# Retention value projection reworked to cover two heads per pass, with 512-wide weights and shared value tiles

A Trainium2 kernel in Tile, reviewed for correctness before it was run.

## The reference

~~~python
import jax, jax.numpy as jnp
from jax import lax
import numpy as np
D_MODEL = 1024
BATCH = 1
SEQ = 512
DEPTH = 1
RET_HEADS = 4
RET_DK = 128
RET_DV = 256
RET_CHUNK = 128
SWA_HEADS = 8
SWA_KV_HEADS = 2
SWA_DH = 64
WINDOW = 128
D_FF = 4 * D_MODEL
EPS = 1e-6
RET_QK = RET_HEADS * RET_DK
RET_V = RET_HEADS * RET_DV
SWA_Q = SWA_HEADS * SWA_DH
SWA_KV = SWA_KV_HEADS * SWA_DH
IN_SPLITS = (RET_QK, RET_QK, RET_V, RET_V, SWA_Q, SWA_KV, SWA_KV, D_MODEL, D_MODEL)
D_IN = sum(IN_SPLITS)
SPLIT_IDX = tuple(int(i) for i in np.cumsum(IN_SPLITS)[:-1])
kernel_name = "hybrid_retention_swa_sinks_block"
def rmsnorm(x, g):
    xf = x.astype(jnp.float32)
    y = xf * lax.rsqrt(jnp.mean(xf * xf, axis=-1, keepdims=True) + EPS)
    return (y * g.astype(jnp.float32)).astype(x.dtype)
def retention_chunkwise(q, k, v):
    B, T, H, dk = q.shape
    dv = v.shape[-1]
    C = RET_CHUNK
    N = T // C
    f32 = jnp.float32
    log_gamma = jnp.log(1.0 - jnp.exp2(-5.0 - jnp.arange(H, dtype=f32)))
    q = q.astype(f32).reshape(B, N, C, H, dk)
    k = k.astype(f32).reshape(B, N, C, H, dk) * (dk ** -0.5)
    v = v.astype(f32).reshape(B, N, C, H, dv)
    pos = jnp.arange(C, dtype=f32)
    diff = pos[:, None] - pos[None, :]
    causal = diff >= 0
    decay = jnp.where(causal[None], jnp.exp(log_gamma[:, None, None] * jnp.where(causal, diff, 0.0)[None]), 0.0)
    qk = jnp.einsum('bnihd,bnjhd->bnhij', q, k) * decay[None, None]
    o_inner = jnp.einsum('bnhij,bnjhe->bnihe', qk, v)
    k_dec = k * jnp.exp(log_gamma[None, :] * (C - 1.0 - pos)[:, None])[None, None, :, :, None]
    kv = jnp.einsum('bnjhd,bnjhe->nbhde', k_dec, v)
    chunk_decay = jnp.exp(log_gamma * C)[None, :, None, None]
    def step(s, kv_n):
        return chunk_decay * s + kv_n, s
    _, s_prev = lax.scan(step, jnp.zeros((B, H, dk, dv), f32), kv)
    q_dec = q * jnp.exp(log_gamma[None, :] * (pos + 1.0)[:, None])[None, None, :, :, None]
    o_cross = jnp.einsum('bnihd,nbhde->bnihe', q_dec, s_prev)
    o = (o_inner + o_cross).reshape(B, T, H, dv)
    mu = jnp.mean(o, axis=-1, keepdims=True)
    var = jnp.mean(jnp.square(o - mu), axis=-1, keepdims=True)
    return (o - mu) * lax.rsqrt(var + EPS)
def swa_gqa_sinks(q, k, v, sinks):
    B, T, Hq, dh = q.shape
    G = k.shape[2]
    R = Hq // G
    W = WINDOW
    N = T // W
    f32 = jnp.float32
    qb = q.reshape(B, N, W, G, R, dh)
    kb = k.reshape(B, N, W, G, dh)
    vb = v.reshape(B, N, W, G, dh)
    pad = ((0, 0), (1, 0), (0, 0), (0, 0), (0, 0))
    kk = jnp.concatenate([jnp.pad(kb, pad)[:, :-1], kb], axis=2)
    vv = jnp.concatenate([jnp.pad(vb, pad)[:, :-1], vb], axis=2)
    s = jnp.einsum('bnigrd,bnjgd->bgrnij', qb, kk).astype(f32) * (dh ** -0.5)
    qpos = jnp.arange(W)[:, None] + W
    kpos = jnp.arange(2 * W)[None, :]
    dist = qpos - kpos
    valid = (dist >= 0) & (dist < W)
    blk_valid = valid[None] & ((jnp.arange(N)[:, None, None] > 0) | (kpos >= W)[None])
    slopes = jnp.exp2(-8.0 / Hq * jnp.arange(1, Hq + 1, dtype=f32)).reshape(G, R)
    s = s - slopes[None, :, :, None, None, None] * dist.astype(f32)[None, None, None, None]
    s = jnp.where(blk_valid[None, None, None], s, -jnp.inf)
    sink = sinks.astype(f32).reshape(G, R)[None, :, :, None, None, None]
    m = jnp.maximum(jnp.max(s, axis=-1, keepdims=True), sink)
    p = jnp.exp(s - m)
    p = p / (jnp.sum(p, axis=-1, keepdims=True) + jnp.exp(sink - m))
    out = jnp.einsum('bgrnij,bnjgd->bnigrd', p, vv.astype(f32))
    return out.reshape(B, T, Hq * dh)
def setup_inputs(seed: int = 0) -> dict:
    key = jax.random.key(seed)
    ks = jax.random.split(key, 13)
    f32 = jnp.float32
    def dense(k, fan_in, fan_out):
        return jax.random.normal(k, (DEPTH, fan_in, fan_out), f32) * (fan_in ** -0.5)
    def gain(k):
        return 1.0 + 0.02 * jax.random.normal(k, (DEPTH, D_MODEL), f32)
    return {
        "x": jax.random.normal(ks[0], (BATCH, SEQ, D_MODEL), f32),
        "pre_mix_norm": gain(ks[1]),
        "w_in": dense(ks[2], D_MODEL, D_IN),
        "w_ret_out": dense(ks[3], RET_V, D_MODEL),
        "w_swa_out": dense(ks[4], SWA_Q, D_MODEL),
        "w_out": dense(ks[5], D_MODEL, D_MODEL),
        "sinks": 0.5 * jax.random.normal(ks[6], (DEPTH, SWA_HEADS), f32),
        "post_mix_norm": gain(ks[7]),
        "pre_mlp_norm": gain(ks[8]),
        "w_up": dense(ks[9], D_MODEL, D_FF),
        "w_down": dense(ks[10], D_FF, D_MODEL),
        "post_mlp_norm": gain(ks[11]),
    }
def reference(x, pre_mix_norm, w_in, w_ret_out, w_swa_out, w_out, sinks, post_mix_norm, pre_mlp_norm, w_up, w_down, post_mlp_norm):
    B, T, _ = x.shape
    dt = x.dtype
    for l in range(DEPTH):
        h = rmsnorm(x, pre_mix_norm[l])
        proj = h @ w_in[l]
        q_r, k_r, v_r, g_r, q_s, k_s, v_s, gate_r, gate_s = jnp.split(proj, SPLIT_IDX, axis=-1)
        ret = retention_chunkwise(q_r.reshape(B, T, RET_HEADS, RET_DK),
                                  k_r.reshape(B, T, RET_HEADS, RET_DK),
                                  v_r.reshape(B, T, RET_HEADS, RET_DV)).reshape(B, T, RET_V)
        ret = (jax.nn.silu(g_r.astype(jnp.float32)) * ret).astype(dt)
        y_r = ret @ w_ret_out[l]
        swa = swa_gqa_sinks(q_s.reshape(B, T, SWA_HEADS, SWA_DH),
                            k_s.reshape(B, T, SWA_KV_HEADS, SWA_DH),
                            v_s.reshape(B, T, SWA_KV_HEADS, SWA_DH),
                            sinks[l]).astype(dt)
        y_s = swa @ w_swa_out[l]
        merged = jax.nn.sigmoid(gate_r) * y_r + jax.nn.sigmoid(gate_s) * y_s
        x = x + rmsnorm(merged @ w_out[l], post_mix_norm[l])
        h = rmsnorm(x, pre_mlp_norm[l])
        u = jnp.square(jax.nn.relu(h @ w_up[l]))
        x = x + rmsnorm(u @ w_down[l], post_mlp_norm[l])
    return x
_drawn_inputs = setup_inputs
def setup_inputs(seed=0):
    import zlib
    import numpy as np
    out = dict(_drawn_inputs(seed))
    spreads = {}
    factors = {'post_mix_norm': 10.402, 'pre_mlp_norm': 44.528, 'post_mlp_norm': 58.345}
    for name, (base, spread) in spreads.items():
        noise = np.random.default_rng([zlib.crc32(name.encode()), seed]).standard_normal(out[name].shape)
        drawn = base * np.exp(spread * noise) if base else spread * noise
        out[name] = __import__('jax').numpy.asarray(drawn.astype(out[name].dtype))
    for name, factor in factors.items():
        out[name] = (out[name] * factor).astype(out[name].dtype)
    return out
~~~

## The kernel before

This version passed the check below.

~~~python
from contextlib import ExitStack
import numpy as np
import concourse.bass as bass
import concourse.tile as tile
from concourse import mybir
from concourse.masks import make_identity
from concourse._compat import with_exitstack
F32 = mybir.dt.float32
F32R = mybir.dt.float32r
AF = mybir.ActivationFunctionType
ALU = mybir.AluOpType
PSUM = bass.MemoryType.PSUM
P = 128
D_MODEL = 1024
SEQ = 512
NT = SEQ // P
KD = D_MODEL // P
RET_HEADS = 4
RET_DK = 128
RET_DV = 256
SWA_HEADS = 8
SWA_KV = 2
SWA_DH = 64
D_FF = 4096
EPS = 1e-6
MASKED = -1.0e30
YR_AT = {0: 0, 1: 1, 2: 2}
H2_AHEAD = 400
CHAIN_AHEAD = 400
SUMS_AHEAD = 0
WARM = 4
QS_AT = 1
C_QR, C_KR, C_VR, C_GR, C_QS, C_KS, C_GATE_R, C_GATE_S = (
    0, 512, 1024, 2048, 3072, 3584, 3840, 4864,
)
def log_gammas():
    return np.log(1.0 - np.exp2(-5.0 - np.arange(RET_HEADS, dtype=np.float64)))
def decay_table():
    pos = np.arange(P)
    t = np.where(
        pos[None, :] >= pos[:, None],
        np.exp(-log_gammas()[:, None, None] * (pos[:, None] + 1)), 0.0,
    )
    return np.ascontiguousarray((t * RET_DK**-0.5).transpose(1, 0, 2).astype(np.float32))
def chunk_table():
    pos, lg = np.arange(P)[:, None], log_gammas()[None, :]
    t = np.stack([np.exp(lg * (P - 1 - pos)) * RET_DK**-0.5, EPS * np.exp(-2 * lg * (pos + 1))], 1)
    return np.ascontiguousarray(t.astype(np.float32))
def distance_table():
    dist = (np.arange(P)[:, None] + P) - np.arange(2 * P)[None, :]
    return np.where((dist >= 0) & (dist < P), -dist, MASKED).astype(np.float32)
def f(ap):
    return ap.bitcast(F32)
@with_exitstack
def block_kernel(ctx, tc, x, pre_mix, w_in, w_ret, w_swa, w_out, sinks, post_mix,
                 pre_mlp, w_up, w_down, post_mlp, decay, chunk, dist, out):
    nc = tc.nc
    x, out = x[0], out[0]
    w_in, w_ret, w_swa, w_out, w_up, w_down = (
        w[0] for w in (w_in, w_ret, w_swa, w_out, w_up, w_down)
    )
    const = ctx.enter_context(tc.tile_pool(name="const", bufs=1))
    stream = ctx.enter_context(tc.tile_pool(name="stream", bufs=4))
    psum = ctx.enter_context(tc.tile_pool(name="psum", bufs=8, space=PSUM))
    small = ctx.enter_context(tc.tile_pool(name="small", bufs=4))
    def bank(shape, name="ps"):
        return psum.tile(shape, F32, tag="ps", name=name)
    ident = const.tile([P, P], F32, name="ident")
    make_identity(nc, ident)
    mhalf = const.tile([P, 4], F32, name="mhalf")
    nc.vector.memset(mhalf, -0.5)
    def rstd_of(sumsq, n, scale):
        ms = small.tile([P, 4], F32, name="ms")
        r = small.tile([P, 4], F32, name="rstd")
        nc.vector.tensor_scalar(ms[:, :n], sumsq, scale, EPS, op0=ALU.mult, op1=ALU.add)
        nc.gpsimd.tensor_tensor(r[:, :n], ms[:, :n], mhalf[:, :n], op=ALU.pow)
        return r
    def split(hi, lo, src):
        nc.scalar.copy(hi, src)
        nc.vector.tensor_tensor(lo, src, f(hi), op=ALU.subtract)
    def raw_tile(shape):
        return stream.tile(shape, F32, name="raw", tag="raw", bufs=2)
    def parts(src, shape):
        hi = stream.tile(shape, F32R, name="whi", tag="whi")
        lo = stream.tile(shape, F32R, name="wlo", tag="wlo")
        split(hi, lo, src)
        return hi, lo
    def load_feature_pair(w, c0):
        nk = w.shape[0] // P
        raw = raw_tile([P, nk, 256])
        nc.sync.dma_start(raw, w[:, c0 : c0 + 256].rearrange("(k p) c -> p k c", p=P))
        return [parts(raw[:, :, b * P : (b + 1) * P], [P, nk, P]) for b in range(2)]
    def load_feature_blocks(w, cols):
        nk = w.shape[0] // P
        raw = raw_tile([P, 2, nk, P])
        for b, c0 in enumerate(cols):
            nc.sync.dma_start(raw[:, b], w[:, c0 : c0 + P].rearrange("(k p) c -> p k c", p=P))
        return [parts(raw[:, b], [P, nk, P]) for b in range(len(cols))]
    def load_moving(w, r0, nr, c0, width):
        raw = raw_tile([P, nr, width])
        nc.sync.dma_start(
            raw, w[r0 * P : (r0 + nr) * P, c0 : c0 + width].rearrange("(k p) c -> p k c", p=P)
        )
        return moving_parts(raw)
    def moving_parts(raw):
        nr, width = raw.shape[1], raw.shape[2]
        h = nr // 2
        tiles = [parts(raw[:, i * h : (i + 1) * h, :], [P, h, width]) for i in range(2)]
        return [(tiles[k // h][0][:, k % h, :], tiles[k // h][1][:, k % h, :]) for k in range(nr)]
    def mm3(ps, a, b, first, last):
        (ah, al), (bh, bl) = a, b
        nc.tensor.matmul(ps, ah, bh, start=first, stop=False)
        nc.tensor.matmul(ps, ah, bl, start=False, stop=False)
        nc.tensor.matmul(ps, al, bh, start=False, stop=last)
    def wino_pool(stack, side="left"):
        return stack.enter_context(tc.tile_pool(name="wx", bufs=1, side=side))
    def wino_tokens(wx, b11, b12, b21, b22, f, dst):
        f11, f12, f21, f22 = f
        nc.vector.tensor_tensor(f11, f11, f12, op=ALU.subtract)
        split(dst[0][:, 0], dst[1][:, 0], f11)
        nc.vector.tensor_tensor(f12, f22, f12, op=ALU.subtract)
        split(dst[0][:, 2], dst[1][:, 2], f12)
        nc.vector.tensor_tensor(f22, f22, f11, op=ALU.add)
        split(dst[0][:, 1], dst[1][:, 1], f22)
        nc.vector.tensor_tensor(f21, f22, f21, op=ALU.subtract)
        split(dst[0][:, 3], dst[1][:, 3], f21)
        sums = [tuple(d[:, i] for d in dst) for i in range(4)]
        return {"11": b11, "21": b21, "22": b22, "t1": sums[0], "t2": sums[1],
                "t3": sums[2], "t4": sums[3]}
    def wino_weights(wx, w, c0):
        raw = raw_tile([P, KD, 256])
        nc.sync.dma_start(raw, w[:, c0 : c0 + 256].rearrange("(k p) c -> p k c", p=P))
        a11, a12 = raw[:, :4, :P], raw[:, 4:, :P]
        a21, a22 = raw[:, :4, P:], raw[:, 4:, P:]
        s31 = wx.tile([P, 2, 4, P], F32, name="s31")
        s24 = wx.tile([P, 2, 4, P], F32, name="s24")
        nc.vector.tensor_tensor(s31[:, 1], a21, a22, op=ALU.add)
        nc.vector.tensor_tensor(s31[:, 0], a11, a21, op=ALU.add)
        p31 = parts(s31, [P, 2, 4, P])
        p1 = parts(raw[:, :, :P], [P, KD, P])
        nc.vector.tensor_tensor(s24[:, 0], s31[:, 1], a11, op=ALU.add)
        nc.vector.tensor_tensor(s24[:, 1], s24[:, 0], a12, op=ALU.add)
        p24 = [wx.tile([P, 2, 4, P], F32R, name=f"p24{i}") for i in range(2)]
        split(p24[0], p24[1], s24)
        p22 = [wx.tile([P, 4, P], F32R, name=f"p22{i}") for i in range(2)]
        split(p22[0], p22[1], a22)
        return {
            "11": tuple(a[:, :4] for a in p1), "12": tuple(a[:, 4:] for a in p1),
            "22": tuple(p22),
            "s1": tuple(a[:, 1] for a in p31), "s3": tuple(a[:, 0] for a in p31),
            "s2": tuple(a[:, 0] for a in p24), "s4": tuple(a[:, 1] for a in p24),
        }
    def wino_pair(wx, a, b, out):
        p16 = bank([P, 2, 256], "wino")
        p57 = bank([P, 2, 256], "wino")
        p2 = bank([P, 256], "wino")
        p34 = bank([P, 2, 256], "wino")
        def product(ps, x, y):
            for k in range(4):
                mm3(
                    ps, tuple(o[:, k] for o in a[x]), tuple(o[:, k] for o in b[y]),
                    k == 0, k == 3,
                )
        pc = wx.tile([P, 256], F32, name="pc", bufs=2)
        q = wx.tile([P, 3, 256], F32, name="q")
        product(p16[:, 0], "11", "11")
        product(p16[:, 1], "s2", "t2")
        nc.scalar.copy(pc, p16[:, 0])
        nc.vector.tensor_tensor(q[:, 0], pc, p16[:, 1], op=ALU.subtract)
        product(p57[:, 0], "s1", "t1")
        product(p57[:, 1], "s3", "t3")
        nc.vector.tensor_tensor(
            q[:, 1:3], p57, q[:, 0:1].to_broadcast([P, 2, 256]), op=ALU.add
        )
        nc.vector.tensor_tensor(out[:, 3], p57[:, 0], q[:, 2], op=ALU.add)
        product(p2, "12", "21")
        nc.vector.tensor_tensor(out[:, 0], p2, pc, op=ALU.add)
        product(p34[:, 0], "s4", "22")
        product(p34[:, 1], "22", "t4")
        nc.vector.tensor_tensor(out[:, 1:3], p34, q[:, 1:3], op=ALU.add)
    hctx = ExitStack()
    hpool = hctx.enter_context(tc.tile_pool(name="hpool", bufs=1))
    hT = [hpool.tile([P, KD, SEQ], F32R, name=f"hT{i}") for i in range(2)]
    def transpose_in(dst, src_of, half):
        for kp in range(KD // 2):
            ps = bank([P, 2, 256], "tin")
            for k in range(2):
                for t in range(2):
                    kk = 2 * kp + k
                    nc.tensor.transpose(
                        ps[:, k, t * P : (t + 1) * P],
                        src_of(t)[:, kk * P : (kk + 1) * P],
                        ident,
                    )
            sl = (slice(None), slice(2 * kp, 2 * kp + 2), slice(half * 256, half * 256 + 256))
            split(dst[0][sl], dst[1][sl], ps)
    bctx = ExitStack()
    kvpool = bctx.enter_context(tc.tile_pool(name="kvpool", bufs=1))
    kv = kvpool.tile([P, NT, 256], F32, name="kv")
    v_next = [kvpool.tile([P, NT, RET_DV], F32R, name=f"v{i}", bufs=2) for i in range(2)]
    xctx = ExitStack()
    xpool = xctx.enter_context(tc.tile_pool(name="xpool", bufs=2))
    xts = [xpool.tile([P, D_MODEL], F32, name="xt", bufs=NT) for _ in range(NT)]
    g_row = xpool.tile([1, D_MODEL], F32, name="g_row", bufs=1)
    ones = xpool.tile([1, P], F32, name="ones", bufs=1)
    def load_x(t):
        nc.sync.dma_start(xts[t], x[t * P : (t + 1) * P, :])
    nc.vector.memset(ones, 1.0)
    nc.sync.dma_start(g_row, pre_mix)
    load_x(0)
    g_pre = [bank([P, 512], "g_pre") for _ in range(2)]
    for n in range(2):
        nc.tensor.matmul(
            g_pre[n], ones, g_row[:, n * 512 : (n + 1) * 512], start=True, stop=True
        )
    def norm_tokens(t):
        ss = small.tile([P, 2], F32, name="ss")
        junk = xpool.tile([P, D_MODEL], F32, name="junk", bufs=1)
        nc.scalar.activation(junk, xts[t], AF.Square, accum_out=ss[:, 0:1])
        r = rstd_of(ss[:, 0:1], 1, 1.0 / D_MODEL)
        h = xpool.tile([P, D_MODEL], F32, name="hn")
        for n in range(2):
            c = slice(n * 512, (n + 1) * 512)
            nc.vector.scalar_tensor_tensor(
                h[:, c], xts[t][:, c], r[:, 0:1], g_pre[n], op0=ALU.mult, op1=ALU.mult
            )
            ps = bank([P, 4, P], "tin")
            for k in range(4):
                kk = 4 * n + k
                nc.tensor.transpose(ps[:, k, :], h[:, kk * P : (kk + 1) * P], ident)
            sl = (slice(None), slice(4 * n, 4 * n + 4), slice(t * P, (t + 1) * P))
            split(hT[0][sl], hT[1][sl], ps)
    def hcol(k, t):
        return tuple(a[:, k, t * P : (t + 1) * P] for a in hT)
    def hrow(k):
        return tuple(a[:, k, :] for a in hT)
    def project_token_block(w, t):
        ps = bank([P, 256], "ptok")
        for k in range(KD):
            mm3(ps, hcol(k, t), w[k], k == 0, k == KD - 1)
        return ps
    def project_v(h):
        w = load_moving(w_in, 0, KD, C_VR + h * RET_DV, RET_DV)
        v = [kvpool.tile([P, NT, RET_DV], F32R, name=f"v{i}", bufs=2) for i in range(2)]
        for t in range(NT):
            split(v[0][:, t, :], v[1][:, t, :], project_token_block(w, t))
        return v
    def project_block(w):
        ps = bank([P, SEQ], "pblk")
        for k in range(KD):
            mm3(ps, (w[0][:, k, :], w[1][:, k, :]), hrow(k), k == 0, k == KD - 1)
        return ps
    def load_raw(c0):
        raw = raw_tile([P, KD, 256])
        nc.sync.dma_start(raw, w_in[:, c0 : c0 + 256].rearrange("(k p) c -> p k c", p=P))
        return raw
    raw_kv = load_raw(C_KS)
    load_x(1)
    raw_v0 = load_raw(C_VR)
    load_x(2)
    load_x(3)
    warm = bank([P, P], "warm")
    for _ in range(WARM):
        nc.tensor.matmul(warm, ident, ident, start=True, stop=True)
    def kv_block(t):
        nc.scalar.copy(kv[:, t, :], project_token_block(w_kv, t))
    def v0_block(t):
        split(v_next[0][:, t, :], v_next[1][:, t, :], project_token_block(w_v0, t))
    norm_tokens(0)
    w_kv = moving_parts(raw_kv)
    kv_block(0)
    norm_tokens(1)
    w_v0 = moving_parts(raw_v0)
    v0_block(0)
    kv_block(1)
    norm_tokens(2)
    v0_block(1)
    kv_block(2)
    norm_tokens(3)
    v0_block(2)
    kv_block(3)
    xctx.close()
    actx = ExitStack()
    apool = actx.enter_context(tc.tile_pool(name="apool", bufs=1, side="right"))
    rpool = bctx.enter_context(tc.tile_pool(name="rpool", bufs=1))
    dpool = bctx.enter_context(tc.tile_pool(name="dpool", bufs=2))
    asmall = bctx.enter_context(tc.tile_pool(name="asmall", bufs=3))
    retT = [apool.tile([P, KD, SEQ], F32R, name=f"retT{i}") for i in range(2)]
    swaT = [apool.tile([P, 4, SEQ], F32R, name=f"swaT{i}") for i in range(2)]
    dist_sb = dpool.tile([P, 2 * P], F32, name="dist_sb", bufs=1)
    nc.sync.dma_start(dist_sb, dist)
    decay_sb = dpool.tile([P, RET_HEADS, P], F32, name="decay_sb", bufs=1)
    nc.sync.dma_start(decay_sb, decay)
    chunk_sb = dpool.tile([P, 2, RET_HEADS], F32, name="chunk_sb", bufs=1)
    nc.sync.dma_start(chunk_sb, chunk)
    sink_sb = dpool.tile([P, SWA_HEADS], F32, name="sink_sb", bufs=1)
    nc.sync.dma_start(sink_sb, sinks.to_broadcast([P, SWA_HEADS]))
    def swa_queries(w):
        ps = project_block(w)
        rows = [slice(g * SWA_DH, (g + 1) * SWA_DH) for g in range(2)]
        qs2 = []
        for g in range(2):
            q2 = dpool.tile([P, SEQ], F32R, name=f"qs2{g}", bufs=1)
            nc.scalar.mul(q2[rows[g]], ps[rows[g]], SWA_DH**-0.5)
            nc.vector.scalar_tensor_tensor(
                q2[rows[1 - g]], ps[rows[g]], SWA_DH**-0.5, f(q2[rows[g]]),
                op0=ALU.mult, op1=ALU.subtract,
            )
            qs2.append(q2)
        return qs2
    def swa_scores(b, qs2):
        bias = dpool.tile([P, 2, 2 * P], F32, name="bias", bufs=2)
        m = asmall.tile([P, 2, NT], F32, name="m")
        den = asmall.tile([P, 2, NT], F32, name="den")
        sexp = asmall.tile([P, 2, NT], F32, name="sexp")
        negm = asmall.tile([P, 2, NT], F32, name="negm")
        probs = []
        for g in range(2):
            head = 2 * b + g
            nc.vector.tensor_scalar(
                bias[:, g, :], dist_sb, float(2.0 ** (-8.0 / SWA_HEADS * (head + 1))), None,
                op0=ALU.mult,
            )
            s = dpool.tile([P, NT, 2 * P], F32, name="s", tag="s")
            for bp in range(2):
                ps = bank([P, 2, 2 * P], "swa_s")
                for i in range(2):
                    blk = 2 * bp + i
                    k0 = max(blk - 1, 0) * P
                    for part in range(2):
                        nc.tensor.matmul(
                            ps[:, i, :], qs2[g][:, blk * P : (blk + 1) * P],
                            ksT[part][:, b // 2, k0 : k0 + 2 * P],
                            start=part == 0, stop=part == 1,
                        )
                for i in range(2):
                    blk = 2 * bp + i
                    lo = P if blk == 0 else 0
                    nc.vector.tensor_tensor_reduce(
                        s[:, blk, lo:], ps[:, i, : 2 * P - lo], bias[:, g, lo:], 1.0,
                        sink_sb[:, head : head + 1], ALU.add, ALU.max,
                        accum_out=m[:, g, blk : blk + 1],
                    )
            nc.vector.tensor_scalar(negm[:, g, :], m[:, g, :], -1.0, None, op0=ALU.mult)
            nc.vector.tensor_scalar(
                sexp[:, g, :], m[:, g, :], -1.0, sink_sb[:, head : head + 1],
                op0=ALU.mult, op1=ALU.add,
            )
            for blk in range(NT):
                lo = P if blk == 0 else 0
                nc.scalar.activation(
                    s[:, blk, lo:], s[:, blk, lo:], AF.Exp, bias=negm[:, g, blk : blk + 1],
                    accum_out=den[:, g, blk : blk + 1],
                )
            nc.scalar.activation(sexp[:, g, :], sexp[:, g, :], AF.Exp)
            nc.vector.tensor_add(den[:, g, :], den[:, g, :], sexp[:, g, :])
            nc.vector.reciprocal(den[:, g, :], den[:, g, :])
            for blk in range(NT):
                lo = P if blk == 0 else 0
                nc.vector.tensor_scalar(
                    s[:, blk, lo:], s[:, blk, lo:], den[:, g, blk : blk + 1], None, op0=ALU.mult
                )
            probs.append(s)
        return probs
    def swa_transpose(probs):
        out = []
        for s in probs:
            psd = bank([P, NT, P], "psd")
            psp = bank([P, NT - 1, P], "psp")
            for blk in range(NT):
                nc.tensor.transpose(psd[:, blk, :], s[:, blk, P:], ident)
            for blk in range(1, NT):
                nc.tensor.transpose(psp[:, blk - 1, :], s[:, blk, :P], ident)
            pd = dpool.tile([P, NT, P], F32, name="pd")
            pp = dpool.tile([P, NT - 1, P], F32, name="pp")
            nc.scalar.copy(pd, psd)
            nc.scalar.copy(pp, psp)
            out.append((pd, pp))
        return out
    def swa_values(b, probs_t):
        pso = bank([P, SEQ], "pso")
        c0 = P + (b // 2) * SWA_DH
        for g, (pd, pp) in enumerate(probs_t):
            rows = slice(g * SWA_DH, (g + 1) * SWA_DH)
            for blk in range(NT):
                o = pso[rows, blk * P : (blk + 1) * P]
                if blk:
                    nc.tensor.matmul(
                        o, kv[:, blk - 1, c0 : c0 + SWA_DH], pp[:, blk - 1, :],
                        start=True, stop=False,
                    )
                nc.tensor.matmul(
                    o, kv[:, blk, c0 : c0 + SWA_DH], pd[:, blk, :], start=blk == 0, stop=True
                )
        split(swaT[0][:, b, :], swaT[1][:, b, :], pso)
    def ret_keys(kT, h):
        ps = bank([P, NT - 1, P], "ret_k")
        for c in range(NT - 1):
            nc.tensor.transpose(ps[:, c, :], kT[:, c * P : (c + 1) * P], ident)
        kd = [dpool.tile([P, NT - 1, P], F32R, name=f"kd{i}", bufs=1) for i in range(2)]
        scale = chunk_sb[:, 0, h : h + 1]
        nc.scalar.mul(kd[0], ps, scale)
        nc.vector.scalar_tensor_tensor(
            kd[1], ps, scale, f(kd[0]), op0=ALU.mult, op1=ALU.subtract
        )
        return kd
    def ret_scores(qT, kT, h):
        ps = bank([P, NT, P], "ret_s")
        for c in range(NT):
            sl = slice(c * P, (c + 1) * P)
            nc.tensor.matmul(ps[:, c, :], kT[:, sl], qT[:, sl], start=True, stop=True)
        p = dpool.tile([P, NT, P], F32, name="pt", bufs=1)
        pt = [dpool.tile([P, NT, P], F32R, name=f"pt{i}", bufs=1) for i in range(2)]
        nc.vector.tensor_tensor(
            p, ps, decay_sb[:, h : h + 1, :].to_broadcast([P, NT, P]), op=ALU.mult
        )
        split(pt[0], pt[1], p)
        return pt
    def ret_states(kd, v, h):
        decayed = float(np.exp(log_gammas()[h] * P))
        states, prev = [], None
        for c in range(NT - 1):
            ps = bank([P, RET_DV], "ret_st")
            mm3(ps, tuple(a[:, c, :] for a in kd), tuple(a[:, c, :] for a in v), True, True)
            st = [dpool.tile([P, RET_DV], F32R, name=f"st{i}", bufs=3) for i in range(2)]
            cur = dpool.tile([P, RET_DV], F32, name="st")
            if prev is None:
                nc.scalar.copy(cur, ps)
            else:
                nc.vector.scalar_tensor_tensor(
                    cur, prev, decayed, ps, op0=ALU.mult, op1=ALU.add
                )
            split(st[0], st[1], cur)
            states.append(st)
            prev = cur
        return states
    def ret_values(q, pt, states, v, h):
        mv = asmall.tile([P, NT, 2], F32, name="mv")
        retn = rpool.tile([P, NT, RET_DV], F32, name="retn")
        pss = []
        for ip in range(2):
            ps = bank([P, 2, RET_DV], "ret_v")
            for i in range(2):
                c = 2 * ip + i
                mm3(
                    ps[:, i, :], tuple(a[:, c, :] for a in pt), tuple(a[:, c, :] for a in v),
                    True, c == 0,
                )
                if c:
                    mm3(
                        ps[:, i, :], tuple(a[:, (c - 1) * P : c * P] for a in q),
                        states[c - 1], False, True,
                    )
            for i in range(2):
                st = asmall.tile([P, nc.vector.BN_STATS_DIM], F32, name="st")
                nc.vector.bn_stats(st, ps[:, i, :])
                nc.vector.bn_aggr(mv[:, 2 * ip + i, :], st)
            pss.append(ps)
        ms = asmall.tile([P, NT], F32, name="rms")
        r = asmall.tile([P, NT], F32, name="rr")
        nc.vector.tensor_scalar(ms, mv[:, :, 1], chunk_sb[:, 1, h : h + 1], None, op0=ALU.add)
        nc.gpsimd.tensor_tensor(r, ms, mhalf, op=ALU.pow)
        for ib in range(NT):
            nc.vector.tensor_scalar(
                retn[:, ib, :], pss[ib // 2][:, ib % 2, :], mv[:, ib, 0:1], r[:, ib : ib + 1],
                op0=ALU.subtract, op1=ALU.mult,
            )
        return retn
    def ret_out(retn, silu, h):
        for e in range(2):
            ps = bank([P, SEQ], "ret_t")
            for t in range(NT):
                nc.tensor.transpose(
                    ps[:, t * P : (t + 1) * P], retn[:, t, e * P : (e + 1) * P], ident
                )
            r = rpool.tile([P, SEQ], F32, name="rg", bufs=2)
            nc.vector.tensor_tensor(r, ps, silu[:, e, :], op=ALU.mult)
            split(retT[0][:, 2 * h + e, :], retT[1][:, 2 * h + e, :], r)
    def load_queries(h):
        return load_feature_blocks(w_in, (C_QS + h * P, C_QR + h * RET_DK))
    pending = None
    q = load_queries(0)
    qs2 = swa_queries(q[0])
    kk2 = dpool.tile([P, SWA_KV, NT, 2, SWA_DH], F32, name="kk2", tag="s")
    ksT = [dpool.tile([P, SWA_KV, SEQ], F32R, name=f"ksT{i}", bufs=1) for i in range(2)]
    for g in range(SWA_KV):
        for i in range(2):
            nc.gpsimd.tensor_copy(kk2[:, g, :, i, :], kv[:, :, g * SWA_DH : (g + 1) * SWA_DH])
        ps = bank([P, SEQ])
        for t in range(NT):
            nc.tensor.transpose(
                ps[:, t * P : (t + 1) * P], kk2[:, g, t].rearrange("p i d -> p (i d)"), ident
            )
        split(ksT[0][:, g, :], ksT[1][:, g, :], ps)
    v0_block(3)
    for h in range(RET_HEADS):
        probs = swa_scores(h, qs2)
        ps = project_block(q[1])
        qT = dpool.tile([P, SEQ], F32, name="qT", bufs=1)
        nc.scalar.copy(qT, ps)
        qc = [dpool.tile([P, SEQ - P], F32R, name=f"qc{i}", bufs=1) for i in range(2)]
        split(qc[0], qc[1], qT[:, P:])
        if pending is not None:
            ret_out(*pending)
        kr = load_feature_blocks(w_in, (C_KR + h * RET_DK,))
        ps = project_block(kr[0])
        kT = dpool.tile([P, SEQ], F32, name="kT", bufs=1)
        nc.scalar.copy(kT, ps)
        probs_t = swa_transpose(probs)
        kd = ret_keys(kT, h)
        v = v_next
        if h + 1 < RET_HEADS:
            v_next = project_v(h + 1)
        pt = ret_scores(qT, kT, h)
        swa_values(h, probs_t)
        states = ret_states(kd, v, h)
        g = load_feature_pair(w_in, C_GR + h * RET_DV)
        silu = rpool.tile([P, 2, SEQ], F32, name="silu")
        if h + 1 < RET_HEADS:
            q = load_queries(h + 1)
        for e in range(2):
            if e == QS_AT and h + 1 < RET_HEADS:
                qs2 = swa_queries(q[0])
            ps = project_block(g[e])
            nc.scalar.activation(silu[:, e, :], ps, AF.Sigmoid)
            nc.vector.tensor_tensor(silu[:, e, :], ps, silu[:, e, :], op=ALU.mult)
        retn = ret_values(qc, pt, states, v, h)
        pending = (retn, silu, h)
    def swa_out(fb, ws):
        ps = bank([P, SEQ], "ys")
        for r in range(4):
            mm3(
                ps, tuple(a[:, r, (fb % 2) * P : (fb % 2 + 1) * P] for a in ws),
                tuple(a[:, r, :] for a in swaT), r == 0, r == 3,
            )
        return ps
    def load_swa(bp):
        raw = raw_tile([P, 4, 256])
        nc.sync.dma_start(
            raw, w_swa[:, bp * 256 : (bp + 1) * 256].rearrange("(k p) c -> p k c", p=P)
        )
        return parts(raw, [P, 4, 256])
    ws = [load_swa(0), load_swa(1)]
    ys_ps = [swa_out(fb, ws[fb // 2]) for fb in range(3)]
    ret_out(*pending)
    bctx.close()
    sgpool = actx.enter_context(tc.tile_pool(name="sgpool", bufs=KD, side="right"))
    ys = []
    for fb in range(KD):
        if fb >= 4 and fb % 2 == 0:
            ws.append(load_swa(fb // 2))
        ps = ys_ps[fb] if fb < 3 else swa_out(fb, ws[fb // 2])
        y = sgpool.tile([P, SEQ], F32, name="ys")
        nc.scalar.copy(y, ps)
        ys.append(y)
    gctx = ExitStack()
    tpool = gctx.enter_context(tc.tile_pool(name="tpool", bufs=1))
    hsum = [tpool.tile([P, 4, 4, 256], F32R, name=f"hsum{i}") for i in range(2)]
    wx = wino_pool(gctx)
    def quad(i, j):
        return tuple(a[:, 4 * i : 4 * i + 4, 256 * j : 256 * j + 256] for a in hT)
    fs = raw_tile([P, 2, 4, 256])
    fb = [fs[:, 0], fs[:, 1], wx.tile([P, 4, 256], F32, name="s31"), wx.tile([P, 4, 256], F32, name="s24")]
    qs = [quad(0, 0), quad(0, 1), quad(1, 0), quad(1, 1)]
    for fq, (hi, lo) in zip(fb, qs):
        nc.vector.tensor_tensor(fq, f(hi), f(lo), op=ALU.add)
    hB = wino_tokens(wx, qs[0], qs[1], qs[2], qs[3], fb, hsum)
    sig = [None] * KD
    def gate(name, bp):
        c0 = C_GATE_S if name == "s" else C_GATE_R
        a = wino_weights(wx, w_in, c0 + bp * 256)
        if name == "s":
            g = sgpool.tile([P, 4, 256], F32, name="sgs", bufs=1)
        else:
            g = sgpool.tile([P, 4, 256], F32, name="sgr", bufs=4)
        wino_pair(wx, a, hB, g)
        for b in range(2):
            fb = 2 * bp + b
            sg = g[:, 2 * b : 2 * b + 2].rearrange("p h c -> p (h c)")
            nc.scalar.activation(sg, sg, AF.Sigmoid, scale=(1.0, -1.0)[b])
            if name == "s":
                nc.vector.tensor_tensor(ys[fb], ys[fb], sg, op=ALU.mult)
            else:
                sig[fb] = sg
    def ret_proj(bp):
        wr = load_feature_pair(w_ret, bp * 256)
        for b in range(2):
            fb = 2 * bp + b
            ps = bank([P, SEQ], "yr")
            for k in range(KD):
                mm3(
                    ps, tuple(a[:, k, :] for a in wr[b]),
                    tuple(a[:, k, :] for a in retT), k == 0, k == KD - 1,
                )
            nc.vector.tensor_tensor(sig[fb], ps, sig[fb], op=ALU.mult)
            nc.vector.tensor_add(sig[fb], sig[fb], ys[fb])
    for bp in range(KD // 2):
        gate("r", bp)
        gate("s", bp)
        if bp in YR_AT:
            ret_proj(YR_AT[bp])
    gctx.close()
    hctx.close()
    mpool = ctx.enter_context(tc.tile_pool(name="mpool", bufs=16))
    fctx = ExitStack()
    wpool = fctx.enter_context(tc.tile_pool(name="wpool", bufs=1))
    wo = []
    def load_wo(n, pool):
        wo.append([pool.tile([P, KD, 512], F32R, name=f"wo{i}{n}") for i in range(2)])
        for kq in range(2):
            raw = raw_tile([P, 4, 512])
            nc.sync.dma_start(
                raw,
                w_out[kq * 512 : (kq + 1) * 512, n * 512 : (n + 1) * 512].rearrange(
                    "(k p) c -> p k c", p=P
                ),
            )
            for k2 in range(2):
                sl = slice(kq * 4 + k2 * 2, kq * 4 + k2 * 2 + 2)
                split(wo[n][0][:, sl, :], wo[n][1][:, sl, :], raw[:, k2 * 2 : k2 * 2 + 2, :])
    merged = []
    done = sorted(YR_AT.values())
    for bp in range(KD // 2):
        if bp not in done:
            ret_proj(bp)
        if bp == len(done):
            load_wo(0, wpool)
        for b in range(2):
            hi = mpool.tile([P, SEQ], F32R, name="mhi", tag="m")
            lo = mpool.tile([P, SEQ], F32R, name="mlo", tag="m")
            split(hi, lo, sig[2 * bp + b])
            merged.append((hi, lo))
    actx.close()
    gpool = ctx.enter_context(tc.tile_pool(name="gpool", bufs=1, side="right"))
    x1 = [gpool.tile([P, D_MODEL], F32, name="x1", bufs=NT) for _ in range(NT)]
    acc = [gpool.tile([P, D_MODEL], F32, name="acc", bufs=NT) for _ in range(NT)]
    tctx = ExitStack()
    tmp = tctx.enter_context(tc.tile_pool(name="tmp", bufs=3, side="right"))
    fpool = fctx.enter_context(tc.tile_pool(name="fpool", bufs=1))
    load_wo(1, fpool)
    g_post = tmp.tile([P, D_MODEL], F32, name="g_post", bufs=1)
    g_mlp = tmp.tile([P, D_MODEL], F32, name="g_mlp", bufs=1)
    nc.sync.dma_start(g_post, post_mix.to_broadcast([P, D_MODEL]))
    nc.sync.dma_start(g_mlp, pre_mlp.to_broadcast([P, D_MODEL]))
    for t in range(NT):
        nc.sync.dma_start(x1[t], x[t * P : (t + 1) * P, :])
    def square_sum(srcs, junk):
        ss = small.tile([P, 2], F32, name="ss2")
        for i, s in enumerate(srcs):
            c = slice(i * 512, (i + 1) * 512)
            nc.scalar.activation(junk[:, c], s, AF.Square, accum_out=ss[:, i : i + 1])
        nc.vector.tensor_add(ss[:, 0:1], ss[:, 0:1], ss[:, 1:2])
        return rstd_of(ss[:, 0:1], 1, 1.0 / D_MODEL)
    h2 = []
    for half in range(2):
        zs = [[None, None], [None, None]]
        for n in range(2):
            for t in range(2):
                tt = 2 * half + t
                ps = bank([P, 512])
                for k in range(KD):
                    mm3(
                        ps, tuple(a[:, tt * P : (tt + 1) * P] for a in merged[k]),
                        tuple(a[:, k, :] for a in wo[n]), k == 0, k == KD - 1,
                    )
                zs[t][n] = ps
        with tc.high_priority(offset=CHAIN_AHEAD):
            for t in range(2):
                tt = 2 * half + t
                hn = tmp.tile([P, D_MODEL], F32, name="zg")
                r = square_sum(zs[t], hn)
                zg = tmp.tile([P, D_MODEL], F32, name="zg")
                for n in range(2):
                    c = slice(n * 512, (n + 1) * 512)
                    nc.vector.tensor_tensor(zg[:, c], zs[t][n], g_post[:, c], op=ALU.mult)
                nc.vector.scalar_tensor_tensor(
                    x1[tt], zg, r[:, 0:1], x1[tt], op0=ALU.mult, op1=ALU.add
                )
                r = square_sum([x1[tt][:, :512], x1[tt][:, 512:]], hn)
                nc.vector.scalar_tensor_tensor(hn, x1[tt], r[:, 0:1], g_mlp, op0=ALU.mult, op1=ALU.mult)
                h2.append(hn)
    GB = 8
    NH = 6
    fctx.close()
    uctx = ExitStack()
    h2pool = uctx.enter_context(tc.tile_pool(name="h2pool", bufs=1))
    h2spool = uctx.enter_context(tc.tile_pool(name="h2spool", bufs=1))
    h2c = [h2pool.tile([P, 3, 4, 256], F32R, name=f"h2c{i}") for i in range(2)]
    h2s = [h2spool.tile([P, 4, 4, 256], F32R, name=f"h2s{i}") for i in range(2)]
    wx = wino_pool(uctx)
    pctx = ExitStack()
    ppool = pctx.enter_context(tc.tile_pool(name="ppool", bufs=1))
    h2b = [ppool.tile([P, 4, 256], F32R, name=f"h2b{i}") for i in range(2)]
    quads = [
        [tuple(a[:, 0] for a in h2c), tuple(h2b)],
        [tuple(a[:, 1] for a in h2c), tuple(a[:, 2] for a in h2c)],
    ]
    h2f = [[acc[2 * i + j].rearrange("p (k c) -> p k c", c=256) for j in range(2)] for i in range(2)]
    u = {}
    def up_half(fb, w, half):
        ps = bank([P, 256], "up")
        for k in range(KD):
            mm3(
                ps, (w[0][:, k, :], w[1][:, k, :]),
                tuple(a[:, k % 4] for a in quads[k // 4][half]), k == 0, k == KD - 1,
            )
        c = slice(half * 256, half * 256 + 256)
        rl = ppool.tile([P, 256], F32, name="rl")
        nc.scalar.activation(rl, ps, AF.Relu)
        nc.scalar.activation(rl, rl, AF.Square)
        split(u[fb][0][:, c], u[fb][1][:, c], rl)
    def transpose_h2(half):
        for kp in range(KD // 2):
            ps = bank([P, 2, 256], "tin")
            for k in range(2):
                kk = 2 * kp + k
                for t in range(2):
                    nc.tensor.transpose(
                        ps[:, k, t * P : (t + 1) * P],
                        h2[2 * half + t][:, kk * P : (kk + 1) * P], ident,
                    )
            i, k0 = kp // 2, 2 * (kp % 2)
            hi, lo = quads[i][half]
            split(hi[:, k0 : k0 + 2], lo[:, k0 : k0 + 2], ps)
            nc.scalar.copy(h2f[i][half][:, k0 : k0 + 2], ps)
    held = {}
    def first_ups(half, fps):
        for fp in fps:
            if half == 0 or fp == 0 and NH > 4:
                held[fp] = load_feature_pair(w_up, fp * 256)
            w = held[fp]
            for b in range(2):
                fb = 2 * fp + b
                if half == 0:
                    u[fb] = tuple(mpool.tile([P, SEQ], F32R, name=f"u{i}", tag="m") for i in range(2))
                up_half(fb, w[b], half)
    with tc.high_priority(offset=H2_AHEAD):
        transpose_h2(0)
    first_ups(0, range(NH // 2 - 1))
    with tc.high_priority(offset=CHAIN_AHEAD):
        transpose_h2(1)
    with tc.high_priority(offset=SUMS_AHEAD):
        h2B = wino_tokens(
            wx, quads[0][0], quads[0][1], quads[1][0], quads[1][1],
            [h2f[0][0], h2f[0][1], h2f[1][0], h2f[1][1]], h2s,
        )
    first_ups(0, (NH // 2 - 1,))
    first_ups(1, range(NH // 2)[::-1])
    pctx.close()
    tctx.close()
    upool = uctx.enter_context(tc.tile_pool(name="upool", bufs=8))
    def up_pair(fp):
        a = wino_weights(wx, w_up, fp * 256)
        rl = upool.tile([P, 4, 256], F32, name="rl", bufs=1)
        wino_pair(wx, a, h2B, rl)
        for b in range(2):
            fb = 2 * fp + b
            pool, tag = (upool, "u") if (fb // 4) % 3 == 2 else (mpool, "m")
            u[fb] = tuple(pool.tile([P, SEQ], F32R, name=f"u{i}", tag=tag) for i in range(2))
            r = rl[:, 2 * b : 2 * b + 2].rearrange("p h c -> p (h c)")
            nc.scalar.activation(r, r, AF.Relu, scale=(1.0, -1.0)[b])
            nc.scalar.activation(r, r, AF.Square)
            split(u[fb][0], u[fb][1], r)
    NG = D_FF // P // GB
    zg = [None] * NT
    ms0 = [None] * NT
    fin = None
    def finish(t, n):
        c = slice(n * 512, (n + 1) * 512)
        junk = fin.tile([P, 512], F32, name="junk2", bufs=1)
        ss = small.tile([P, 1], F32, name=f"ssf{n}")
        nc.scalar.activation(junk, acc[t][:, c], AF.Square, accum_out=ss)
        if n == 0:
            zg[t] = fin.tile([P, D_MODEL], F32, name="zg", bufs=NT)
            ms0[t] = small.tile([P, 1], F32, name="ms0")
            nc.vector.tensor_scalar(ms0[t], ss, 1.0 / D_MODEL, EPS, op0=ALU.mult, op1=ALU.add)
            nc.vector.tensor_tensor(zg[t][:, c], acc[t][:, c], g_out[:, c], op=ALU.mult)
            return
        r = small.tile([P, 1], F32, name="rf")
        nc.vector.tensor_scalar(
            ss, ss, 1.0 / D_MODEL, ms0[t][:, 0:1], op0=ALU.mult, op1=ALU.add
        )
        nc.gpsimd.tensor_tensor(r, ss, mhalf[:, 0:1], op=ALU.pow)
        nc.vector.tensor_tensor(zg[t][:, c], acc[t][:, c], g_out[:, c], op=ALU.mult)
        for i in (1, 0):
            c = slice(i * 512, (i + 1) * 512)
            nc.vector.scalar_tensor_tensor(
                zg[t][:, c], zg[t][:, c], r[:, 0:1], x1[t][:, c], op0=ALU.mult, op1=ALU.add
            )
            nc.sync.dma_start(out[t * P : (t + 1) * P, c], zg[t][:, c])
    for fp in range(NH // 2, GB // 2):
        up_pair(fp)
    for g in range(NG):
        last = g == NG - 1
        nxt = (g + 1) * GB // 2
        if last:
            uctx.close()
            fin = ctx.enter_context(tc.tile_pool(name="fin", bufs=1))
            g_out = fin.tile([P, D_MODEL], F32, name="g_out")
            nc.sync.dma_start(g_out, post_mlp.to_broadcast([P, D_MODEL]))
        for n in range(2):
            cols = slice(n * 512, (n + 1) * 512)
            pss = [bank([P, 512], "down") for _ in range(NT)]
            def down(t, k, w):
                mm3(
                    pss[t], tuple(a[:, t * P : (t + 1) * P] for a in u[g * GB + k]), w,
                    k == 0, k == GB - 1,
                )
            def accumulate(t):
                if g == 0:
                    nc.scalar.copy(acc[t][:, cols], pss[t])
                else:
                    nc.vector.tensor_tensor(acc[t][:, cols], pss[t], acc[t][:, cols], op=ALU.add)
                if last:
                    finish(t, n)
            if last and n == 1:
                w = []
                for q in range(2):
                    w += load_moving(w_down, g * GB + q * 4, 4, n * 512, 512)
                for t in range(NT):
                    for k in range(GB):
                        down(t, k, w[k])
                    accumulate(t)
                continue
            for q in range(2):
                w = load_moving(w_down, g * GB + q * 4, 4, n * 512, 512)
                for t in range(NT):
                    for k in range(4):
                        down(t, q * 4 + k, w[k])
                if q == 1:
                    for t in range(NT):
                        accumulate(t)
                if not last:
                    up_pair(nxt + 2 * n + q)
_INS = ['x', 'pre_mix_norm', 'w_in', 'w_ret_out', 'w_swa_out', 'w_out', 'sinks', 'post_mix_norm',
        'pre_mlp_norm', 'w_up', 'w_down', 'post_mlp_norm']
def kernel(**inputs):
    import concourse.bacc as bacc
    from concourse.bass_utils import run_bass_kernel_spmd
    nc = bacc.Bacc("TRN2", target_bir_lowering=False, num_devices=1, dynamic_dma_scratch_size=64)
    arrays, args = {}, []
    given = [(n, np.ascontiguousarray(inputs[n])) for n in _INS]
    for name, a in given + [("decay", decay_table()), ("chunk", chunk_table()), ("dist", distance_table())]:
        arrays[f"in_{name}"] = a
        args.append(
            nc.dram_tensor(f"in_{name}", a.shape, mybir.dt.from_np(a.dtype), kind="ExternalInput").ap()
        )
    args.append(nc.dram_tensor("out_0", (1, SEQ, D_MODEL), F32, kind="ExternalOutput").ap())
    with tile.TileContext(nc) as tc:
        block_kernel(tc, *args)
    r = run_bass_kernel_spmd(nc, [arrays], core_ids=[0])
    return r.results[0]["out_0"]
~~~

## The change

The retention values are projected for a pair of heads at once. Each stationary token block then streams 512 weight columns and fills a whole PSUM bank, instead of running twice at 256 columns. Heads 0 and 1 are projected up front, with the last token block left until after the key transposes so that the tensor engine has work there. Heads 2 and 3 are projected inside the head loop at `h == 2`, into the same single-buffered tiles, and each head reads its own half.

~~~diff
--- before.py
+++ after.py
@@ -196,9 +196,11 @@
             split(dst[0][sl], dst[1][sl], ps)
     bctx = ExitStack()
     kvpool = bctx.enter_context(tc.tile_pool(name="kvpool", bufs=1))
     kv = kvpool.tile([P, NT, 256], F32, name="kv")
-    v_next = [kvpool.tile([P, NT, RET_DV], F32R, name=f"v{i}", bufs=2) for i in range(2)]
+    def v_tiles():
+        return [kvpool.tile([P, NT, 2 * RET_DV], F32R, name=f"v{i}", bufs=1) for i in range(2)]
+    v2 = v_tiles()
     xctx = ExitStack()
     xpool = xctx.enter_context(tc.tile_pool(name="xpool", bufs=2))
     xts = [xpool.tile([P, D_MODEL], F32, name="xt", bufs=NT) for _ in range(NT)]
     g_row = xpool.tile([1, D_MODEL], F32, name="g_row", bufs=1)
@@ -238,14 +240,17 @@
         ps = bank([P, 256], "ptok")
         for k in range(KD):
             mm3(ps, hcol(k, t), w[k], k == 0, k == KD - 1)
         return ps
-    def project_v(h):
-        w = load_moving(w_in, 0, KD, C_VR + h * RET_DV, RET_DV)
-        v = [kvpool.tile([P, NT, RET_DV], F32R, name=f"v{i}", bufs=2) for i in range(2)]
-        for t in range(NT):
-            split(v[0][:, t, :], v[1][:, t, :], project_token_block(w, t))
-        return v
+    def load_v(h):
+        return load_moving(w_in, 0, 4, C_VR + h * RET_DV, 2 * RET_DV) + load_moving(
+            w_in, 4, 4, C_VR + h * RET_DV, 2 * RET_DV
+        )
+    def v_block(v, w, t):
+        ps = bank([P, 2 * RET_DV], "pv")
+        for k in range(KD):
+            mm3(ps, hcol(k, t), w[k], k == 0, k == KD - 1)
+        split(v[0][:, t, :], v[1][:, t, :], ps)
     def project_block(w):
         ps = bank([P, SEQ], "pblk")
         for k in range(KD):
             mm3(ps, (w[0][:, k, :], w[1][:, k, :]), hrow(k), k == 0, k == KD - 1)
@@ -255,31 +260,24 @@
         nc.sync.dma_start(raw, w_in[:, c0 : c0 + 256].rearrange("(k p) c -> p k c", p=P))
         return raw
     raw_kv = load_raw(C_KS)
     load_x(1)
-    raw_v0 = load_raw(C_VR)
     load_x(2)
     load_x(3)
     warm = bank([P, P], "warm")
     for _ in range(WARM):
         nc.tensor.matmul(warm, ident, ident, start=True, stop=True)
     def kv_block(t):
         nc.scalar.copy(kv[:, t, :], project_token_block(w_kv, t))
-    def v0_block(t):
-        split(v_next[0][:, t, :], v_next[1][:, t, :], project_token_block(w_v0, t))
     norm_tokens(0)
     w_kv = moving_parts(raw_kv)
     kv_block(0)
-    norm_tokens(1)
-    w_v0 = moving_parts(raw_v0)
-    v0_block(0)
-    kv_block(1)
-    norm_tokens(2)
-    v0_block(1)
-    kv_block(2)
-    norm_tokens(3)
-    v0_block(2)
-    kv_block(3)
+    for t in range(1, NT):
+        norm_tokens(t)
+        kv_block(t)
+    w_v = load_v(0)
+    for t in range(NT - 1):
+        v_block(v2, w_v, t)
     xctx.close()
     actx = ExitStack()
     apool = actx.enter_context(tc.tile_pool(name="apool", bufs=1, side="right"))
     rpool = bctx.enter_context(tc.tile_pool(name="rpool", bufs=1))
@@ -491,9 +489,9 @@
             nc.tensor.transpose(
                 ps[:, t * P : (t + 1) * P], kk2[:, g, t].rearrange("p i d -> p (i d)"), ident
             )
         split(ksT[0][:, g, :], ksT[1][:, g, :], ps)
-    v0_block(3)
+    v_block(v2, w_v, NT - 1)
     for h in range(RET_HEADS):
         probs = swa_scores(h, qs2)
         ps = project_block(q[1])
         qT = dpool.tile([P, SEQ], F32, name="qT", bufs=1)
@@ -507,11 +505,13 @@
         kT = dpool.tile([P, SEQ], F32, name="kT", bufs=1)
         nc.scalar.copy(kT, ps)
         probs_t = swa_transpose(probs)
         kd = ret_keys(kT, h)
-        v = v_next
-        if h + 1 < RET_HEADS:
-            v_next = project_v(h + 1)
+        if h == 2:
+            v2, w_v = v_tiles(), load_v(h)
+            for t in range(NT):
+                v_block(v2, w_v, t)
+        v = [a[:, :, (h % 2) * RET_DV : (h % 2 + 1) * RET_DV] for a in v2]
         pt = ret_scores(qT, kT, h)
         swa_values(h, probs_t)
         states = ret_states(kd, v, h)
         g = load_feature_pair(w_in, C_GR + h * RET_DV)
~~~

## The check

The check is the build for the chip, then a run in the instruction-level simulator with its race detector on. The run must end, and the outputs must be finite and agree with the reference within bounds. The ways it can end:

A. it passes
B. a data race: two accesses to the same memory (SBUF, PSUM or DRAM) that nothing orders, a PSUM bank conflict among them
C. a semaphore race: a wait that different increments can meet, or an increment or clear that is not ordered with a wait and can change what the wait sees
D. deadlock or hang: instructions wait on each other for ever, whether the build finds the cycle, the simulator stops, or the run times out
E. NaN or inf turns up in an output or on the way
F. wrong values: finite, but they differ from the reference by more than the check allows
G. a read of memory that was never written or still holds another tile's data, or an access out of bounds
H. the build refuses the kernel: no space, an operand or instruction that the hardware rules do not allow, or a check of the builder such as low-precision accumulation
I. the chip stops the program with an error

## The review, before the run

**SBUF space: safe.** The old `v0`/`v1` were [P, 4, 256] with two buffers, 8 KiB per partition each. The new ones are [P, 4, 512] with one buffer, also 8 KiB. `raw` at [P, 4, 512] is 8 KiB, as [P, 8, 256] was. `whi`/`wlo` at [P, 2, 512] are 4 KiB, as [P, 4, 256] was.

**PSUM width: safe.** `bank([P, 2 * RET_DV], "pv")` is 512 fp32, exactly one 2 KiB bank. Each matmul has a 512-column moving operand, which is the limit.

**Indices: safe.** `load_v(h)` covers rows 0–511 and 512–1023. The concatenated list has eight entries, which match `hcol(k, t)` for k = 0..7. Columns start at `C_VR + h * RET_DV`, with h = 0 or 2. The slice `(h % 2) * RET_DV` picks the right head.

**Reuse of `v2` at `h == 2`: safe.** The last readers of the old pair are head 1's `ret_states` and `ret_values`, both emitted before the new writes. Tile orders the new first write behind their release.

**Weight slots at `h == 2`: safe.** `load_v(2)` needs four `whi` and four `wlo`. The earlier holders, `q` and `kr`, have had their last use by then. All four `v_block` calls come before `load_feature_pair` asks for more.

**Weight slots for heads 0 and 1: the place to trust least.** `stream` has `bufs=4`, so there are four `whi` and four `wlo` slots.
- `moving_parts` makes two tiles of each tag per call, and `load_v` calls it twice. `w_v` therefore holds 4 of 4.
- The first two take free slots. The other two wait for `w_kv`, whose last reader `kv_block(3)` is already emitted. That part resolves.
- The loop `for t in range(NT - 1)` runs blocks 0, 1 and 2. Block 3 is left to `v_block(v2, w_v, NT - 1)`, and it reads all eight k entries, hence all four pairs. No `w_v` slot can be released before it.
- Between the two stands `q = load_queries(0)`, whose two `parts` calls need two new `whi` and two new `wlo` slots. None is free until block 3's matmuls have run.
- The old code had the same deferral in `v0_block(3)`, but `w_v0` held only 2 of 4 slots. The queries took the two that `w_kv` released.

**Can the scheduler hoist block 3?** Its inputs (`hT`, `w_v`, the `v2` slots) do not depend on the queries, so the data allows it. Its output bank does not. Every PSUM tile goes through `bank`, which sets `tag="ps"`, and tiles of one tag get their first write in code order.
- `qs2 = swa_queries(q[0])` takes a `pblk` bank first. The two `ksT` transposes take banks next, and only then comes block 3's `pv` bank.
- The first write of `pblk` is a matmul on `q[0]`'s `whi`, which has no slot.

The cycle is:
1. `q[0]`'s `whi` waits for a `w_v` slot.
2. The `w_v` release waits for `v_block(…, NT - 1)`.
3. That block's `pv` bank waits its turn behind `pblk`.
4. `pblk` waits for `q[0]`'s `whi`.

Eight physical banks do not help, because the obstacle is order within the tag and not a shortage of banks. The raw tiles do not matter either: both are free once the splits have read them. No high-priority block surrounds this code, and priority could not break the cycle anyway. The slot allocation should fail at build time.

**Other classes.** Tile generates the semaphores and the new code adds no manual ones. Each `pv` bank is one accumulation group, started at k = 0 and stopped at k = 7, so `has_written` handling is clean. All four token rows of `v2` would be written before `ret_states` reads them. The numerics keep the three-term hi/lo product, with the same sums over k.

Chances: A 6%, B 1%, C 0.5%, D 89%, E 0.5%, F 1%, G 1%, H 1%, I 0%.

Forecast: D.

## The result

The version deadlocked.

~~~text
DeadlockException: Deadlock detected!
Tile bias_1295 (needed by I-1300, InstTensorScalarPtr from kernel.py::318) is waiting for a slot of tag 'bias' (without tag= or offset=, a tile's tag is its name) of pool 'dpool' (bufs=2); all of that tag's slots are held by bias_535, bias_906.
Tile whi_448 (needed by I-450, InstTensorCopy from kernel.py::79) is waiting for a slot of tag 'whi' (without tag= or offset=, a tile's tag is its name) of pool 'stream' (bufs=4); all of that tag's slots are held by whi_321, whi_325, whi_331, whi_335.
Tile raw_754 (needed by I-755, InstDMACopy from kernel.py::91) is waiting for a slot of tag 'raw' (without tag= or offset=, a tile's tag is its name) of pool 'stream' (bufs=2); all of that tag's slots are held by raw_445, raw_629.
If the tiles on a line above must be live at the same time, raise bufs= for their tag or give some of them another tag.
  line 849, in kernel: with tile.TileContext(nc) as tc:
~~~

## The repair

A later version passed the same check. Against the failing version:

~~~diff
--- before.py
+++ after.py
@@ -275,7 +275,7 @@
         norm_tokens(t)
         kv_block(t)
     w_v = load_v(0)
-    for t in range(NT - 1):
+    for t in range(NT):
         v_block(v2, w_v, t)
     xctx.close()
     actx = ExitStack()
@@ -490,7 +490,6 @@
                 ps[:, t * P : (t + 1) * P], kk2[:, g, t].rearrange("p i d -> p (i d)"), ident
             )
         split(ksT[0][:, g, :], ksT[1][:, g, :], ps)
-    v_block(v2, w_v, NT - 1)
     for h in range(RET_HEADS):
         probs = swa_scores(h, qs2)
         ps = project_block(q[1])
~~~

## Which parts matter

Each of these was run through the same check:

- only the part of the repair at lines 278 to 278 (from `for t in range(NT - 1):`) of the failing version: deadlocked, as before
- only the part of the repair at lines 493 to 493 (from `v_block(v2, w_v, NT - 1)`) of the failing version: read memory that it had not written, or went out of bounds ("RuntimeError: Attempt to read data for sbuf tensor v0_83 (id: 11) accessed memory that's uninitialized")

## Why

**The fault.** `stream` has `bufs=4`, so there are four `whi` slots and four `wlo` slots. The order of events in the code is:

1. `w_v = load_v(0)` calls `load_moving` twice. Each call makes two tiles of each tag through `moving_parts`. `w_v` therefore takes all four slots of both tags once `w_kv` has been released.
2. `for t in range(NT - 1):` runs token blocks 0, 1 and 2.
3. `q = load_queries(0)` needs two more `whi` and two more `wlo` tiles. `swa_queries(q[0])` then takes a PSUM bank, and the two `ksT` groups take one each.
4. `v_block(v2, w_v, NT - 1)` reads all eight k entries, and so all four pairs of `w_v`.

The holder `w_v` is allocated first. The waiter, the queries' `whi`, comes second in code order. The holder's last reader comes third, after the waiter.

The numbers in the message agree. In `load_queries(0)` the raw tile is `raw_445`, its two DMAs are 446 and 447, and the two parts are 448 and 449. The copy is then I-450, the instruction said to need `whi_448`. The holders `whi_321, whi_325, whi_331, whi_335` are the four `whi` tiles of `w_v`.

Block 3 does not read the queries, but its `pv` bank shares `tag="ps"` with `pblk`. Tiles of one tag get their first write in code order, and the first write of `pblk` needs the queries' weights. So the queries wait for `w_v`, `w_v` waits for block 3, and block 3 waits behind the queries.

The version before kept only two of four slots in `w_v0`. The queries could use the pair that `w_kv` released.

**The other two lines of the message are consequences.** Line 91 is the DMA in `load_feature_pair`, whose first call is `g` in head 0. `raw_445` waits on its own splits. The next raw tile, for `kr`, is `raw_629`, and its splits queue behind the queries' for a `whi` slot. `bias` gets one tile per `swa_scores` call, so `bias_1295` is the third. Writing it needs only `dist_sb`, and the readers of the first two are stalled.

**The repair.** It moves block 3 in front of `load_queries(0)`. Every reader of `w_v` then precedes the waiter, so the slots can be released. This is a cure and not a silencing.

Both lines are needed, and the part runs show why:
- With only `range(NT)`, the late call remains as a second projection of block 3. It still holds `w_v`, and the build deadlocked.
- With only the late call removed, the build got through, so that call is what closes the cycle. Row 3 of the first pair's value tiles was then never written, and the run stopped on uninitialised `v0_83`. That is the tile of the first `v_tiles()` call. Row 3 is read in `ret_values`, since `ret_states` stops at `NT - 1`.

**Not settled.** The message lists no PSUM wait, so the `ps` order as the reason block 3 could not run early is inferred from the allocation rule. Six `bufs` for `whi` and `wlo` should also break the cycle, if SBUF has room (not run). More `bias` or `raw` slots alone would give `whi_448` nothing (not run).

## On a chip

No program reaches a chip, because the exception is raised at `with tile.TileContext(nc) as tc:` during the build. The cycle is real under this slot budget and order of issue, so the same waits on a chip would never be met. The Trainium skill's page "Debugging Trainium Hangs" names an unsatisfiable set of dependencies as a cause of kernel hangs.

## The review in hindsight

The review was right, and the message names the holders it predicted. The deciding step was to count slots against the last reader: "`w_v` therefore holds 4 of 4", followed by the observation that `load_queries(0)` stands between `w_v` and its last reader. It then tested whether block 3 could be hoisted, and closed that escape with the shared `ps` tag. Comparing with the old `v0_block(3)`, where only two of four slots were held, explained why the same deferral had been harmless.

One small flaw is in the line "All four token rows of `v2` would be written before `ret_states` reads them." `ret_states` reads rows 0 to 2 only, and row 3 is read in `ret_values` at `c == 3`. The forecast does not depend on it. The remark that raw tiles "do not matter" holds for the cause, although a stalled raw tile does appear in the report as a consequence.

## What to carry to other kernels

When a change widens a load so that one operand needs more tiles of a shared tag, count the slots it holds until its last reader, not at its allocation. If it fills the tag, check every other tile of that tag that stands in the code between the allocation and that reader: it gets no slot until a held tile's last reader has run, so see whether anything keeps that reader behind it. A deferred use that was harmless with half the slots can close a cycle. In a deadlock report with several waiters, find the one whose holders need that waiter's own progress: the first line printed may be only a consequence.
